# A change to a kernel

A Trainium2 kernel in raw Bass. Each change is traced through the code before it is run; then its result is given, and at the end why.

## The inputs

From the reference program:

~~~python
D_MODEL = 1024
BATCH = 1
SEQ = 1024
DEPTH = 1
GRID_W = 64
MEM_TOKENS = 256
MLSTM_HEADS = 4
MLSTM_QK_DIM = 64
MLSTM_V_DIM = 128
MLSTM_CHUNK = 64
MLSTM_CONV = 5
NA_HEADS = 8
NA_HEAD_DIM = 32
NA_WIN_ROWS = 8
NA_WIN_COLS = 16
MEM_HEADS = 4
MEM_HEAD_DIM = 64
N_BRANCH = 3
D_FF = 4 * D_MODEL
EPS = 1e-6
MLSTM_QK_W = MLSTM_HEADS * MLSTM_QK_DIM
MLSTM_V_W = MLSTM_HEADS * MLSTM_V_DIM
NA_W = NA_HEADS * NA_HEAD_DIM
MEM_W = MEM_HEADS * MEM_HEAD_DIM
IN_SPLITS = (2 * MLSTM_QK_W, MLSTM_V_W, MLSTM_V_W, 2 * MLSTM_HEADS, 2 * MLSTM_HEADS,
             3 * NA_W, MEM_W, N_BRANCH * D_MODEL)
D_IN = sum(IN_SPLITS)
A_DK = 128
A_DV = 128
A_HEADS = D_MODEL // (2 * A_DV)
CONV_K = 4
B_DK = 128
B_DV = 128
B_HEADS = D_MODEL // (2 * B_DV)
ROPE_BASE = 10000.0
CHUNK = 64
N_GROUPS = 8
EXPERTS_PER_GROUP = 8
N_EXPERTS = N_GROUPS * EXPERTS_PER_GROUP
TOP_K = 2
D_EXPERT = 256
A_QK = A_HEADS * A_DK
A_V = A_HEADS * A_DV
A_CONV = 2 * A_QK + A_V
B_QK = B_HEADS * B_DK
def setup_inputs(seed=0):
    out = dict(first_inputs(seed))
    for name, value in second_inputs(seed + 1).items():
        if name != "x":
            out[name + "_2"] = value
    return out
def setup_inputs(seed=0):
    import zlib
    import numpy as np
    out = dict(_drawn_inputs(seed))
    spreads = {}
    factors = {'conv_b': 4.02,
     'b_igate': 8.0,
     'g_na_q': 4.163,
     'g_na_k': 4.412,
     'rpb': 4.382,
     'g_mem': 4.277,
     'g_mem_q': 4.787,
     'g_mem_k': 6.107,
     'attn_norm_2': 3.197,
     'norm_a_2': 6.521,
     'norm_b_2': 8.0,
     'ffn_norm_2': 4.17,
     'final_norm_2': 2.868}
    for name, (base, spread) in spreads.items():
        noise = np.random.default_rng([zlib.crc32(name.encode()), seed]).standard_normal(out[name].shape)
        drawn = base * np.exp(spread * noise) if base else spread * noise
        out[name] = jnp.asarray(drawn.astype(out[name].dtype))
    for name, factor in factors.items():
        out[name] = (out[name] * factor).astype(out[name].dtype)
    return out
~~~

## The kernel

This version passes the check below. Parts that the changes do not touch are left out, as marked.

~~~python
from contextlib import ExitStack
import numpy as np
import concourse.bass as bass
from concourse import mybir
ALU = mybir.AluOpType
ACT = mybir.ActivationFunctionType
AX = mybir.AxisListType
F32 = mybir.dt.float32
I32 = mybir.dt.int32
U32 = mybir.dt.uint32
F32R = mybir.dt.float32r
P = 128
BANK = 512
D = 1024
S = 1024
KT = D // P
TT = S // P
MEM = 256
EPS = 1e-6
D_FF = 4096
M_HEADS, M_QK, M_V, M_CONV = 4, 64, 128, 5
NA_HEADS, NA_HD, GRID_W, WIN_R, WIN_C = 8, 32, 64, 8, 16
MEM_HEADS, MEM_HD = 4, 64
# ... lines 24 to 30 left out
        self.sem = ctx.enter_context(nc.semaphore(name))
# ... lines 32 to 41 left out
class Chip:
    def __init__(self, nc, ctx, io):
        self.nc, self.io, self.ctx = nc, io, ctx
        self.psum = ctx.enter_context(nc.psum_tensor("banks", [P, 8, BANK], F32))
        self.raw = ctx.enter_context(nc.sbuf_tensor("raw_weights", [P, KT, HALF], F32))
# ... lines 47 to 56 left out
    def bank(self, i, n=BANK, parts=P):
        return self.psum[0:parts, i, 0:n]
    def sb(self, mem, name, shape, dt=F32):
        return mem.enter_context(self.nc.sbuf_tensor(name, shape, dt))
    def sem(self, mem, name):
        return mem.enter_context(self.nc.semaphore(name))
# ... lines 63 to 102 left out
C_QK, C_V, C_O, C_NAQK, C_NAV, C_MEMKV = range(6)
# ... lines 104 to 132 left out
        def _(sp):
            load(sp, sizes[0::2])
        @block.scalar
        def _(act):
            load(act, sizes[1::2])
            act.wait_ge(c.consts_landed, 16 * c.n_consts)
# ... lines 139 to 154 left out
        normed = c.sem(mem, name + "_normed")
        transposed = c.sem(mem, name + "_transposed")
        copied = c.sem(mem, name + "_copied")
# ... lines 158 to 169 left out
        block = mem.enter_context(nc.Block())
# ... lines 171 to 187 left out
        def _(act):
            for i in range(n):
                x_there(act, i)
                if i >= 2:
                    act.wait_ge(squared, i - 1)
                nc.scalar.activation(junk[:, i % 2, :], tile(i), ACT.Square, accum_out=ss[:, i:i + 1]).then_inc(squared, 1)
        @block.gpsimd
        def _(pl):
            pool.then_wait(pl, nc.gpsimd.memset(half[:, :], -0.5))
            for i in range(n):
                pl.wait_ge(squared, i + 1)
                pool.then_wait(pl, nc.gpsimd.tensor_scalar(ms[:, i:i + 1], ss[:, i:i + 1], 1.0 / D, EPS, ALU.mult, ALU.add))
                nc.gpsimd.tensor_tensor(rstd[:, i:i + 1], ms[:, i:i + 1], half[:, :], ALU.pow).then_inc(rstd_ready, 1)
# ... lines 201 to 253 left out
        last = pe.matmul(out, acts[:, k, m * P:(m + 1) * P], w[:, k, :], start=(k == 0), stop=(k == kt - 1))
    return last
def mm_channels(pe, out, acts, t0, nt, w, c0, kt=KT):
    for k in range(kt):
        last = pe.matmul(out, w[:, k, c0:c0 + P], acts[:, k, t0:t0 + nt], start=(k == 0), stop=(k == kt - 1))
    return last
PASSES = ((0, 0), (0, 1), (1, 0))
def split_tokens(pe, bank, acts, pair, w, kt=KT):
# ... lines 262 to 268 left out
def split_channels(pe, out, acts, t0, nt, w, c0, kt=KT):
# ... lines 270 to 274 left out
def mlstm_inputs(c, hT, qk_raw, qkT, v_sb, og, row):
    nc = c.nc
    PAD = M_CONV // 2
# ... lines 278 to 281 left out
        copied = c.sem(mem, "in1_copied")
# ... lines 283 to 291 left out
        block = mem.enter_context(nc.Block())
        I, X, T1, DCUM, A, M = range(6)
        @block.sync
        def _(sp):
            c.load_chunks(sp, C_O + 1 + RING)
# ... lines 297 to 387 left out
def mlstm(c, qk_raw, qkT, v_sb, og, m_row, Pt, row, q_wide):
    nc = c.nc
    PAD = M_CONV // 2
    with ExitStack() as mem:
# ... lines 392 to 403 left out
        q_widened = c.sem(mem, "ml_q_widened")
# ... lines 405 to 407 left out
        exp_done = c.sem(mem, "ml_exp_done")
# ... lines 409 to 411 left out
        out_there = c.sem(mem, "ml_out_there")
        out_taken = c.sem(mem, "ml_out_taken")
# ... lines 414 to 418 left out
        I, X, T1, DCUM, A, M = range(6)
# ... lines 420 to 428 left out
        block = mem.enter_context(nc.Block())
# ... lines 430 to 533 left out
        def _(act):
            act.wait_ge(cols_copied, 1)
            def squares(h):
                for t in range(TT):
# ... lines 538 to 540 left out
                    s_act.done(nc.scalar.activation(junk[:, :], hs[:, t // 2, t % 2, h * M_V:(h + 1) * M_V], ACT.Square,
                                                    accum_out=ss[:, i:i + 1]))
# ... lines 543 to 559 left out
        def _(pl):
            s_pool.done(nc.gpsimd.memset(q_wide, 0.0))
            s_pool.then_wait(pl, nc.gpsimd.memset(half[:, :], -0.5))
            def widen(h):
                hp = M_QK * (h % 2)
# ... lines 565 to 569 left out
            for h in range(M_HEADS):
                for j in range(TT):
# ... lines 572 to 576 left out
                    at = w_at(1, j, j)
# ... lines 578 to 580 left out
                    at = w_at(0, j, j)
# ... lines 582 to 586 left out
def attention_inputs(c, hT, memT, naT, v_na, qmT, kmT, v_mem):
    nc = c.nc
    units = [(C_NAQK, hT, m, 512, NA_HD, naT, 0) for m in range(TT)]
# ... lines 590 to 593 left out
    with ExitStack() as mem:
# ... lines 595 to 605 left out
        normed = c.sem(mem, "at_normed")
        turned = c.sem(mem, "at_turned")
        turned_copied = c.sem(mem, "at_turned_copied")
        block = mem.enter_context(nc.Block())
        @block.sync
        def _(sp):
            c.load_chunks(sp, C_BRANCH + 1)
        @block.tensor
        def _(pe):
            def turn(i):
                w = units[i][3]
                pe.wait_ge(normed, i + 1)
                if i >= 2:
                    pe.wait_ge(turned_copied, i - 1)
# ... lines 620 to 622 left out
                last.then_inc(turned, 1)
# ... lines 624 to 634 left out
        def _(act):
            for i, (j, _, m, w, *_) in enumerate(units):
# ... lines 637 to 639 left out
                if i >= NR:
                    act.wait_ge(turned, i - NR + 1)
# ... lines 642 to 650 left out
        def _(pl):
            pool.then_wait(pl, nc.gpsimd.memset(half[:, :], -0.5))
            for i, (_, _, _, w, hd, *_) in enumerate(units):
                g = w // hd
                pl.wait_ge(summed, i + 1)
                pool.then_wait(pl, nc.gpsimd.tensor_scalar(ms[:, i, 0:g], ss[:, i, 0:g], 1.0 / hd, EPS, ALU.mult, ALU.add))
                nc.gpsimd.tensor_tensor(rstd[:, i, 0:g], ms[:, i, 0:g], half[:, :].to_broadcast([P, g]), ALU.pow).then_inc(rstd_ready, 1)
        @block.vector
        def _(dve):
            def copy(i):
                _, _, m, w, _, dst, gain = units[i]
                dve.wait_ge(turned, i + 1)
                nb = w // P
                nc.vector.tensor_tensor(dst[:, 0:nb, m * P:(m + 1) * P],
                                        c.bank(NB + i % 2)[:, 0:w].rearrange("p (a b) -> p a b", a=nb),
                                        c.k["g_heads"][:, gain:gain + nb].unsqueeze(2).to_broadcast([P, nb, P]),
                                        ALU.mult).then_inc(turned_copied, 1)
            for i, (j, _, m, w, hd, *_) in enumerate(units):
                g = w // hd
                dve.wait_ge(taken, i + 1)
                nc.vector.tensor_reduce(ss[:, i, 0:g], sq[:, i % NR, 0:w].rearrange("p (g d) -> p g d", d=hd),
                                        AX.X, ALU.add).then_inc(summed, 1)
                if i >= 2:
                    copy(i - 2)
                dve.wait_ge(rstd_ready, i + 1)
                for lo, hi, q in ((0, 256, j != C_MEMKV), (256, 512, False)):
                    if lo < w:
                        v = raw[:, i % NR, lo:hi].rearrange("p (g d) -> p g d", d=hd)
                        r = rstd[:, i, lo // hd:hi // hd].unsqueeze(2).to_broadcast([P, 256 // hd, hd])
                        ins = nc.vector.scalar_tensor_tensor(v, v, hd ** -0.5 if q else 1.0, r, ALU.mult, ALU.mult)
# ... lines 681 to 918 stand in the diff
    NB = 4
    with ExitStack() as mem:
        turned = c.sem(mem, name + "_turned")
        copied = c.sem(mem, name + "_copied")
        upper_taken = c.sem(mem, name + "_upper_taken")
        block = mem.enter_context(nc.Block())
        @block.tensor
        def _(pe):
            for i, (src, dst, m, w) in enumerate(units):
                if i >= NB:
                    pe.wait_ge(copied, i - NB + 1)
                for k in range(w // P):
                    last = nc.tensor.transpose(c.bank(i % NB)[:, k * P:(k + 1) * P], src[:, m, k * P:(k + 1) * P], c.k["ident"][:, :])
                last.then_inc(turned, 1)
        @block.vector
        def _(dve):
            for i, (src, dst, m, w) in enumerate(units):
                dve.wait_ge(turned, i + 1)
                to = dst[:, 0:w // P, m * P:(m + 1) * P]
                b = c.bank(i % NB)[:, 0:w].rearrange("p (a b) -> p a b", b=P)
                if upper is None:
                    nc.vector.tensor_copy(to, b).then_inc(copied, 1)
                else:
# ... lines 942 to 944 left out
                    take_lower(nc.vector, to, b, up).then_inc(copied, 1)
def gated_branches(c, whole, hT, branches, yT):
# ... lines 947 to 949 left out
    with ExitStack() as mem:
# ... lines 951 to 961 left out
        block = mem.enter_context(nc.Block())
# ... lines 963 to 989 left out
        def _(act):
            for i in range(len(parts)):
                act.wait_ge(gate_there, i + 1)
                if i % 4 == 3:
                    act.sem_inc(c.used, 1)
                if i >= 3:
                    act.wait_ge(multiplied, i - 2)
                nc.scalar.activation(gate[:, i % 3, :], c.bank(i % NB), ACT.Sigmoid).then_inc(gate_done, 1)
        @block.vector
        def _(dve):
# ... lines 1000 to 1004 left out
            for i, (n, b, ch, th) in enumerate(parts):
# ... lines 1006 to 1008 left out
                dst = y if b == 0 else prod[:, i % 2, :]
                if n_added >= 2:
                    dve.wait_ge(added, n_added - 1)
                nc.vector.tensor_tensor(dst, gate[:, i % 3, :], c.bank(NB + i % NB), ALU.mult).then_inc(multiplied, 1)
# ... lines 1013 to 1028 left out
        block = mem.enter_context(nc.Block())
        @block.sync
        def _(sp):
            if first_load is not None:
                sp.dma_start(x_sb[:, :, :], first_load.rearrange("(t p) n -> p t n", p=P)).then_inc(x_there, 16)
            c.load_chunks(sp, load_to)
# ... lines 1035 to 1072 left out
        block = mem.enter_context(nc.Block())
        QUARTERS = D_FF // D
        @block.sync
        def _(sp):
            c.load_chunks(sp, C_IN2 + 2)
# ... lines 1078 to 1138 left out
        block = mem.enter_context(nc.Block())
        @block.sync
        def _(sp):
            sp.dma_start(dram.rearrange("(t p) n -> p t n", p=P), sb_ap).then_inc(stored, 16)
            sp.wait_ge(stored, 16)
def delta_inputs(c, hT, qkv, gate, small, ss, conv):
    nc = c.nc
    PAD = A_CONV_K - 1
# ... lines 1147 to 1150 left out
        zeroed = c.sem(mem, "di_zeroed")
# ... lines 1152 to 1155 left out
        copied = c.sem(mem, "di_copied")
# ... lines 1157 to 1159 left out
        turned = c.sem(mem, "di_turned")
        turned_copied = c.sem(mem, "di_turned_copied")
        squared = c.sem(mem, "di_squared")
        junk = c.sb(mem, "di_junk", [P, G_DIM])
        block = mem.enter_context(nc.Block())
        NB = 4
        @block.sync
        def _(sp):
            c.load_chunks(sp, C_IN2 + 9)
# ... lines 1169 to 1211 left out
                last = nc.tensor.transpose(c.bank(g % NB)[:, m * 8:(m + 1) * 8], small_T[:, m * P:(m + 1) * P], c.k["ident"][0:8, 0:8])
# ... lines 1213 to 1261 left out
            def copy(ch):
                for g in range(2):
                    b = 2 * ch + g
                    dve.wait_ge(turned, b + 1)
                    nc.vector.tensor_copy(qkv[:, 4 * g:4 * g + 4, ch * P:(ch + 1) * P],
                                          c.bank(NB + b % 4).rearrange("p (a b) -> p a b", a=4)).then_inc(turned_copied, 1)
# ... lines 1268 to 1302 left out
GROUPS = 2
GW = 2 * G_DIM
def delta_rule(c, qkv, o, small, ss, scratch):
    nc = c.nc
    H, C = A_HEADS, TT
    with ExitStack() as mem:
# ... lines 1309 to 1312 left out
        qd, decT, attnT, AT, M, X, T, U = (scratch[:, i, :] for i in range(8))
# ... lines 1314 to 1327 left out
        A = Steps(nc, mem, "dr_act_steps")
# ... lines 1329 to 1334 left out
        block = mem.enter_context(nc.Block())
# ... lines 1336 to 1361 left out
                        last = nc.tensor.transpose(head(c.bank(i), h), head(src, h), c.k["ident"][:, :])
# ... lines 1363 to 1377 left out
                        last = nc.tensor.transpose(head(c.bank(2 + gr), h), head(cols(U, gr), h), c.k["ident"][:, :])
# ... lines 1379 to 1556 left out
def retention_inputs(c, hT, q, k, v, gate, tables):
# ... lines 1558 to 1560 left out
    GROUPS = TT // 2
# ... lines 1562 to 1566 left out
        turned = c.sem(mem, "ri_rotated")
        V = Steps(nc, mem, "ri_dve_steps")
        block = mem.enter_context(nc.Block())
        def place(t, i):
            n, m = i // GROUPS % 2, i % GROUPS
            return t[:, 2 * m:2 * m + 2, n * HALF:(n + 1) * HALF]
        def bank(i):
            return c.bank(i % NB).rearrange("p (t n) -> p t n", t=2)
        @block.sync
        def _(sp):
            sp.dma_start(cos[:, :, :], c.io["t_cos"]).then_inc(tables_there, 16)
            sp.dma_start(sin[:, :, :], c.io["t_sin"]).then_inc(tables_there, 16)
            c.load_chunks(sp, C_OUT2 + 1)
        @block.tensor
        def _(pe):
            for i in range(8 * GROUPS):
                j = C_IN2 + 8 + i // GROUPS
                if i % GROUPS == 0:
                    c.wait_split(pe, j)
                if i >= NB:
                    pe.wait_ge(taken, i - NB + 1)
                split_tokens(nc.tensor, c.bank(i % NB), hT, i % GROUPS, c.parts(j)).then_inc(product, 1)
# ... lines 1589 to 1633 left out
        def _(act):
            act.wait_ge(taken, 6 * GROUPS)
            for i in range(6 * GROUPS, 8 * GROUPS):
                act.wait_ge(product, i + 1)
                chunk_used(act, i)
                nc.scalar.activation(place(gate, i), bank(i), ACT.Silu).then_inc(taken, 1)
# ... lines 1640 to 1657 left out
        block = mem.enter_context(nc.Block())
        @block.sync
        def _(sp):
            sp.dma_start(decay[:, :, :], c.io["t_decay"]).then_inc(s["decay"], 16)
# ... lines 1662 to 1684 left out
                        last = nc.tensor.transpose(head(c.bank(i), h), head(src[:, m, :], h), c.k["ident"][:, :])
# ... lines 1686 to 1724 left out
            def finish(m):
                dve.wait_ge(s["ors"], m + 1)
                for h in range(H):
                    ins = nc.vector.scalar_tensor_tensor(head(o[:, m, :], h), head(c.bank(4 + m % 2), h), ors[:, m, h:h + 1],
                                                         head(o[:, m, :], h), ALU.mult, ALU.mult)
                ins.then_inc(s["o_done"], 1)
# ... lines 1731 to 1760 left out
        io = self.c.io
        pick = slice(expert, expert + 1) if isinstance(expert, int) else bass.ds(expert, 1)
        for dst, w in ((self.gate, "w_gate_2"), (self.up, "w_up_2")):
# ... lines 1764 to 1767 left out
        src = self.c.io["w_down_2"][pick, :, :].rearrange("e (k p) n -> p (e k) n", p=P)
# ... lines 1769 to 1772 left out
def route(c, hT, experts, weights, of_token, to_pick, overflow):
    nc = c.nc
    with ExitStack() as mem:
        def t(name, *shape, dt=F32):
            return c.sb(mem, "ro_" + name, [P, *shape], dt)
        E, NG, PG = N_EXPERTS, N_GROUPS, PER_GROUP
# ... lines 1779 to 1786 left out
        M = t("M", TT, E)
# ... lines 1788 to 1790 left out
        rank, place, place2, slotf = (t(n, TT, 2) for n in ("rank", "place", "place2", "slotf"))
# ... lines 1792 to 1812 left out
        block = mem.enter_context(nc.Block())
        @block.sync
        def _(sp):
            sp.wait_ge(logits_there, 2)
            experts.load(sp, 0, 0)
# ... lines 1818 to 1839 left out
            nc.tensor.matmul(c.bank(6)[0:1, 0:P], ovexp[:, :], c.k["ident"][:, :], start=True, stop=True).then_inc(ovrow_there, 1)
# ... lines 1841 to 1948 left out
        at = c.sb(mem, "ex_at", [P, 2], U32)
# ... lines 1950 to 1959 left out
        turned = c.sem(mem, "ex_x_turned")
# ... lines 1961 to 1972 left out
        block = mem.enter_context(nc.Block())
# ... lines 1974 to 2053 left out
            def turn(p, q, n):
                if later(p):
                    pe.wait_ge(xT_ready, p * 2)
                pe.wait_ge(x_there[q], n * 16 + 16)
                pe.sem_inc(passed_pe, 1)
                for k in range(KT):
                    last = nc.tensor.transpose(c.bank(k // 4)[:, k % 4 * P:(k % 4 + 1) * P], xg[:, q, k * P:(k + 1) * P], c.k["ident"][:, :])
                last.then_inc(turned, 1)
# ... lines 2062 to 2070 left out
                    last = nc.tensor.transpose(c.bank(3)[:, f * P:(f + 1) * P], h[:, f * P:(f + 1) * P], c.k["ident"][:, :])
# ... lines 2072 to 2151 left out
def combine(c, x_sb, y_rows, weights, out):
    nc = c.nc
    with ExitStack() as mem:
# ... lines 2155 to 2164 left out
        normed = c.sem(mem, "co_normed")
        stored = c.sem(mem, "co_stored")
        block = mem.enter_context(nc.Block())
        @block.gpsimd
        def _(pl):
            G.then_wait(pl, nc.gpsimd.memset(half[:, :], -0.5))
            for m in range(TT):
                pl.wait_ge(squared, m + 1)
                G.then_wait(pl, nc.gpsimd.tensor_scalar(rstd[:, m:m + 1], ss[:, m:m + 1], 1.0 / D, EPS, ALU.mult, ALU.add))
                nc.gpsimd.tensor_tensor(rstd[:, m:m + 1], rstd[:, m:m + 1], half[:, :], ALU.pow).then_inc(rstd_ready, 1)
        @block.vector
        def _(dve):
            def norm(m):
                dve.wait_ge(rstd_ready, m + 1)
                x = x_sb[:, m, :]
                nc.vector.scalar_tensor_tensor(x, x, rstd[:, m:m + 1], c.k["final_norm"][:, :], ALU.mult, ALU.mult).then_inc(normed, 1)
# ... lines 2181 to 2191 left out
        def _(act):
            for m in range(TT):
                act.wait_ge(summed, 2 * m + 2)
                if m >= 2:
                    act.wait_ge(squared, m - 1)
                nc.scalar.activation(junk[:, m % 2, :], x_sb[:, m, :], ACT.Square, accum_out=ss[:, m:m + 1]).then_inc(squared, 1)
        @block.sync
        def _(sp):
            for m in range(TT):
                sp.dma_start(g[:, m, :, :], y_rows[2 * m * P:2 * (m + 1) * P, :].rearrange("(p k) n -> p k n", k=2)).then_inc(rows_there[m], 16)
            for m in range(TT):
                sp.wait_ge(normed, m + 1)
                sp.dma_start(out[0, m * P:(m + 1) * P, :], x_sb[:, m, :]).then_inc(stored, 16)
            sp.wait_ge(stored, 16 * TT)
# ... lines 2206 to 2210 left out
        def _(pl):
            start = 0
            for i in range(1, len(ids) + 1):
                if i == len(ids) or ids[i] != ids[i - 1] + 1:
                    pl.sem_clear(range(ids[start], ids[i - 1] + 1))
                    start = i
def build(nc, io, out):
    with ExitStack() as ctx:
# ... lines 2219 to 2222 left out
        flat = x_sb[:, :, :].rearrange("p t n -> p (t n)")
# ... lines 2224 to 2228 left out
        hnT = flat[:, 4 * S:6 * S].rearrange("p (k n) -> p k n", k=2)
        hcT = flat[:, 6 * S:8 * S].rearrange("p (k n) -> p k n", k=2)
        with ExitStack() as b1:
            hT = c.sb(b1, "hT", [P, KT, S])
            with ExitStack() as rg:
                c.ring = c.sb(rg, "weight_ring", [P, RING, KT, BANK])
                with ExitStack() as ml:
# ... lines 2236 to 2239 left out
                    tiles += [(mem_rows[i * P:(i + 1) * P, :], c.k["g_mem"], memT, i * P) for i in range(MEM // P)]
                    norm_transpose(c, "n1", tiles, RING, source="dram")
                    qk_raw = c.sb(ml, "qk_raw", [P, 4, S + M_CONV - 1])
                    v_sb = c.sb(ml, "v_m", [P, TT, M_HEADS, M_V + 1])
                    og = c.sb(ml, "og", [P, TT, BANK])
                    m_row = c.sb(ml, "ml_m_row", [8, S])
                    Pt = c.sb(ml, "ml_weights", [P, TT * (TT + 1) * P])
                    def row(i):
                        return m_row[:, :] if i == 5 else Pt[0:8, i * S:(i + 1) * S]
                    mlstm_inputs(c, hT, qk_raw, hmT, v_sb, og, row)
                    mlstm(c, qk_raw, hmT, v_sb, og, m_row, Pt, row, hcT)
                with ExitStack() as at:
                    load_consts(c, at, [("g_heads", [P, 8])])
                    naT = c.sb(at, "naT", [P, 4, S])
                    v_na = c.sb(at, "v_na", [P, TT, 256])
# ... lines 2255 to 2267 stand in the diff
        parts = ctx.enter_context(ExitStack())
        h_parts = part_places(parts, "2")
        with ExitStack() as n2:
            load_consts(c, n2, [("g_ffn_row", [P, D])])
            tiles = [(x_sb[:, i, :], c.k["g_ffn_row"][:, :], h_parts[1], i * P) for i in range(TT)]
            norm_transpose(c, "n2", tiles, 0, upper=h_parts[0], then_split=C_FFN)
        with ExitStack() as ff:
            u_parts = [c.sb(ff, "uT_" + part, [P, KT, S])[:, :, :] for part in ("upper", "lower")]
            ffn(c, h_parts, x_sb, u_parts)
        recycle_semaphores(c)
        second = ctx.enter_context(ExitStack())
        load_consts(c, second, [
# ... lines 2280 to 2296 left out
        with ExitStack() as rt:
            q, k, v = (c.sb(rt, "rt_" + n, [P, TT, BANK]) for n in "qkv")
            with ExitStack() as tb:
                tables = c.sb(tb, "t_cos", [P, TT, P]), c.sb(tb, "t_sin", [P, TT, P])
# ... lines 2301 to 2367 left out
    return np.ascontiguousarray(np.asarray(g).reshape(tiles, P).T)
def rows(g):
    g = np.asarray(g).reshape(1, -1)
    return np.ascontiguousarray(np.repeat(g, P, axis=0))
def head_gains(a):
    names = ("g_na_q", "g_na_k", "g_mem_q", "g_mem_k")
# ... lines 2374 to 2398 stand in the diff
    from concourse.bass_utils import run_bass_kernel_spmd
    a = {k: np.asarray(v) for k, v in inputs.items()}
    arrays = host_constants()
    for name in ("x", "mem"):
        arrays[name] = a[name]
    for name in ("w_in", "w_proj_mlstm", "w_proj_na", "w_mem_kv", "w_proj_mem", "w_out", "w_up", "w_down",
# ... lines 2405 to 2434 left out
    feeds, io = {}, {}
    for name, v in arrays.items():
        v = np.ascontiguousarray(v)
        feeds["in_" + name] = v
        io[name] = nc.dram_tensor("in_" + name, v.shape, mybir.dt.from_np(v.dtype), kind="ExternalInput").ap()
# ... lines 2440 to 2443 left out
~~~

## The check

Each version is built for the chip and then run in the instruction-level simulator with its race detector on. The run must end, and the outputs must be finite and agree with the reference within bounds. A version can fail by a data race, a semaphore race, a deadlock, NaN or inf, wrong values, a read of memory that it has not written, or a refusal by the build. The simulator fills memory that was never written with NaN and refuses most reads of bytes that still belong to an earlier tile.

## Change 1, to the kernel above

~~~diff
--- before.py
+++ after.py
@@ -681,238 +681,204 @@
                 ins.then_inc(normed, 1)
             copy(n - 2)
             copy(n - 1)
-def window_tiles(t):
-    rows_n = S // GRID_W
-    lo = min(max(2 * t - WIN_R // 2, 0), rows_n - WIN_R)
-    hi = min(max(2 * t + 1 - WIN_R // 2, 0), rows_n - WIN_R) + WIN_R
-    return lo // 2, (hi + 1) // 2
-NA_WIDE = 5 * P
-NA_EDGE = [0, 1, TT - 2, TT - 1]
-NA_TABLE = NA_WIDE + len(NA_EDGE) * 4 * P
+def window_row(r):
+    return min(max(r - WIN_R // 2, 0), S // GRID_W - WIN_R)
+WINDOW = WIN_R * GRID_W
+NA_EDGE = (2 * WIN_R - 1) * GRID_W
+NA_TABLE = NA_EDGE + WINDOW
 def bias_at(t):
-    return NA_WIDE + NA_EDGE.index(t) * 4 * P if t in NA_EDGE else 0
-def neighbourhood(c, naT, v_na, h_tok, q_wide):
+    first, second = (window_row(r) - r + WIN_R - 1 for r in (2 * t, 2 * t + 1))
+    return NA_EDGE if first == second else first * GRID_W
+def attention(c, naT, v_na, qmT, kmT, v_mem, hnT, hcT, tables):
     nc = c.nc
-    units = [(h, t) for h in range(NA_HEADS) for t in range(TT)]
+    units = [("mem", t, hp) for t in range(TT) for hp in range(2)]
+    units += [("na", t, 2 * g + x) for g in range(2) for t in range(TT) for x in range(2)]
     n = len(units)
-    NS = 4
+    NS, NP, NT, MK = 3, 6, 2, MEM // P
+    banks_before = [0]
+    rounds_before = [0]
+    for kind, _, hp in units:
+        banks_before.append(banks_before[-1] + (1 if kind == "mem" else 2))
+        rounds_before.append(rounds_before[-1] + (1 if kind == "mem" or hp % 2 else 0))
+    round_of_bank = [rounds_before[u] for u in range(n) for _ in range(banks_before[u + 1] - banks_before[u])]
     with ExitStack() as mem:
-        bias = c.sb(mem, "na_bias", [P, 2, NA_TABLE])
-        sc = c.sb(mem, "na_scores", [P, NS, NA_WIDE])
-        pT = c.sb(mem, "na_pT", [P, 2, NA_WIDE])
-        mx = c.sb(mem, "na_max", [P, n])
-        nmx = c.sb(mem, "na_negmax", [P, n])
-        den = c.sb(mem, "na_den", [P, n])
-        rden = c.sb(mem, "na_rden", [P, n])
-        bias_there = [c.sem(mem, f"na_bias_there_{i}") for i in range(2)]
-        zeroed = c.sem(mem, "na_zeroed")
-        q_widened = c.sem(mem, "na_q_widened")
-        scores = c.sem(mem, "na_scores_there")
-        biased = c.sem(mem, "na_biased")
-        max_ready = c.sem(mem, "na_max_ready")
-        exp_done = c.sem(mem, "na_exp_done")
-        turned = c.sem(mem, "na_turned")
-        turned_copied = c.sem(mem, "na_turned_copied")
-        out_there = c.sem(mem, "na_out_there")
-        rden_ready = c.sem(mem, "na_rden_ready")
-        out_taken = c.sem(mem, "na_out_taken")
+        v_odd = c.sb(mem, "at_v_odd", [P, TT - 1, 256])
+        sc = c.sb(mem, "at_scores", [P, NS, 2, WINDOW])
+        pT = c.sb(mem, "at_pT", [P, NP, BANK])
+        mx = c.sb(mem, "at_max", [P, n, 2])
+        nmx = c.sb(mem, "at_negmax", [P, n, 2])
+        den = c.sb(mem, "at_den", [P, n, 2])
+        rden = c.sb(mem, "at_rden", [P, n, 2])
+        odd_there = c.sem(mem, "at_v_odd_there")
+        bias_there = [c.sem(mem, f"at_bias_there_{i}") for i in range(len(tables))]
+        scores = c.sem(mem, "at_scores_there")
+        biased = c.sem(mem, "at_biased")
+        max_ready = c.sem(mem, "at_max_ready")
+        exp_done = c.sem(mem, "at_exp_done")
+        rden_ready = c.sem(mem, "at_rden_ready")
+        normed = c.sem(mem, "at_normed")
+        turned = c.sem(mem, "at_p_turned")
+        copied = c.sem(mem, "at_p_copied")
+        out_there = c.sem(mem, "at_out_there")
+        out_taken = c.sem(mem, "at_out_taken")
         block = mem.enter_context(nc.Block())
-        def pair(i):
-            return c.psum[:, 2 * i:2 * i + 2, :].rearrange("p b n -> p (b n)")
-        @block.gpsimd
-        def _(pl):
-            nc.gpsimd.memset(q_wide, 0.0).then_inc(zeroed, 1)
-            pl.wait_ge(zeroed, 1)
-            for h in range(NA_HEADS):
-                hp = NA_HD * (h % 4)
-                if h >= 4:
-                    pl.wait_ge(scores, TT * (h - 3))
-                nc.gpsimd.tensor_copy(q_wide[hp:hp + NA_HD, h % 4, :], naT[hp:hp + NA_HD, h // 4, :]).then_inc(q_widened, 1)
-                pl.wait_ge(q_widened, h + 1)
+        def place(head):
+            return head % len(tables)
+        def na_before(u):
+            return sum(kind == "na" for kind, _, _ in units[:u])
+        def out_bank(r):
+            return 6 + r % 2
         @block.sync
         def _(sp):
-            for h in range(NA_HEADS):
-                if h >= 2:
-                    sp.wait_ge(biased, TT * (h - 1))
-                sp.dma_start(bias[:, h % 2, :], c.io["na_bias"][h]).then_inc(bias_there[h % 2], 16)
+            sp.dma_start(v_odd[0:64, :, :], v_na[64:P, 0:TT - 1, :]).then_inc(odd_there, 16)
+            sp.dma_start(v_odd[64:P, :, :], v_na[0:64, 1:TT, :]).then_inc(odd_there, 16)
+            for head in range(NA_HEADS):
+                if head >= len(tables):
+                    earlier = head - len(tables)
+                    last = units.index(("na", TT - 1, earlier // 2))
+                    sp.wait_ge(biased, 2 * na_before(last) + earlier % 2 + 1)
+                sp.dma_start(tables[place(head)], c.io["na_bias"][head]).then_inc(bias_there[place(head)], 16)
         @block.tensor
         def _(pe):
-            def score(i):
-                h, t = units[i]
-                k0, k1 = window_tiles(t)
-                if t == 0:
-                    pe.wait_ge(q_widened, h + 1)
+            def score(u):
+                kind, t, hp = units[u]
+                if u >= 2:
+                    pe.wait_ge(max_ready if units[u - 2][0] == "na" else exp_done, u - 1)
+                b = 2 * (u % 2)
+                for j in range(2):
+                    if kind == "mem":
+                        rows = slice(MEM_HD * j, MEM_HD * (j + 1))
+                        last = nc.tensor.matmul(c.bank(b + j, MEM), qmT[rows, hp, t * P:(t + 1) * P], kmT[rows, hp, :], start=True, stop=True)
+                        continue
+                    lo = NA_HD * ((2 * hp + j) % 4)
+                    rows = slice(lo, lo + NA_HD)
+                    for e in range(2):
+                        at = t * P + e * GRID_W
+                        k0 = window_row(2 * t + e) * GRID_W
+                        last = nc.tensor.matmul(c.psum[e * GRID_W:(e + 1) * GRID_W, b + j, :], naT[rows, hp // 2, at:at + GRID_W],
+                                                naT[rows, 2 + hp // 2, k0:k0 + WINDOW], start=True, stop=True,
+                                                tile_position=(lo, e * GRID_W))
+                last.then_inc(scores, 1)
+            def turn(u):
+                pe.wait_ge(normed, u + 1)
+                for i in range(banks_before[u], banks_before[u + 1]):
+                    if i >= NT:
+                        pe.wait_ge(copied, i - NT + 1)
+                    for k in range(4):
+                        if units[u][0] == "mem":
+                            p = sc[:, u % NS, k // MK, k % MK * P:(k % MK + 1) * P]
+                        else:
+                            p = sc[:, u % NS, i - banks_before[u], k * P:(k + 1) * P]
+                        last = nc.tensor.transpose(c.bank(4 + i % NT)[:, k * P:(k + 1) * P], p, c.k["ident"][:, :])
+                    last.then_inc(turned, 1)
+            def values(u):
+                kind, t, hp = units[u]
+                if rounds_before[u + 1] == rounds_before[u]:
+                    return
+                r = rounds_before[u]
+                pe.wait_ge(copied, banks_before[u + 1])
+                if r >= 2:
+                    pe.wait_ge(out_taken, r - 1)
+                if kind == "mem":
+                    for k in range(MK):
+                        for j in range(2):
+                            at = (MK * j + k) * P
+                            head = 2 * hp + j
+                            last = nc.tensor.matmul(c.psum[MEM_HD * j:MEM_HD * (j + 1), out_bank(r), 0:P],
+                                                    v_mem[:, k, head * MEM_HD:(head + 1) * MEM_HD],
+                                                    pT[:, banks_before[u] % NP, at:at + P], start=(k == 0), stop=(k == MK - 1))
+                else:
+                    if r == 2 * TT:
+                        pe.wait_ge(odd_there, 32)
+                    for e in range(2):
+                        row = window_row(2 * t + e)
+                        v = v_odd if row % 2 else v_na
+                        for k in range(4):
+                            for j in range(4):
+                                head = hp // 2 * 4 + j
+                                i = banks_before[u - 1] + j
+                                at = e * GRID_W
+                                last = nc.tensor.matmul(c.psum[NA_HD * j:NA_HD * (j + 1), out_bank(r), at:at + GRID_W],
+                                                        v[:, row // 2 + k, head * NA_HD:(head + 1) * NA_HD],
+                                                        pT[:, i % NP, k * P + e * GRID_W:k * P + (e + 1) * GRID_W],
+                                                        start=(k == 0), stop=(k == 3), tile_position=(0, NA_HD * j))
+                last.then_inc(out_there, 1)
+            score(0)
+            for i in range(n + 2):
+                if i + 1 < n:
+                    score(i + 1)
+                if 1 <= i <= n:
+                    turn(i - 1)
                 if i >= 2:
-                    pe.wait_ge(biased, i - 1)
-                keys = (k1 - k0) * P
-                for lo in range(0, keys, BANK):
-                    hi = min(lo + BANK, keys)
-                    last = nc.tensor.matmul(pair(i % 2)[:, lo:hi], q_wide[:, h % 4, t * P:(t + 1) * P],
-                                            naT[:, 2 + h // 4, k0 * P + lo:k0 * P + hi], start=True, stop=True)
-                last.then_inc(scores, 1)
-            def turn(i):
-                h, t = units[i]
-                k0, k1 = window_tiles(t)
-                pe.wait_ge(exp_done, i + 1)
-                if i >= 2:
-                    pe.wait_ge(out_taken, i - 1)
-                for k in range(k1 - k0):
-                    last = nc.tensor.transpose(pair(2 + i % 2)[:, k * P:(k + 1) * P], sc[:, i % NS, k * P:(k + 1) * P], c.k["ident"][:, :])
-                last.then_inc(turned, 1)
-            def values(i):
-                h, t = units[i]
-                k0, k1 = window_tiles(t)
-                pe.wait_ge(turned_copied, i + 1)
-                for k in range(k1 - k0):
-                    last = nc.tensor.matmul(pair(2 + i % 2)[:, 768:768 + NA_HD], pT[:, i % 2, k * P:(k + 1) * P],
-                                            v_na[:, k0 + k, h * NA_HD:(h + 1) * NA_HD], start=(k == 0), stop=(k == k1 - k0 - 1))
-                last.then_inc(out_there, 1)
+                    values(i - 2)
+        @block.vector
+        def _(dve):
+            def maximum(u):
+                kind, t, hp = units[u]
+                dve.wait_ge(scores, u + 1)
+                b = 2 * (u % 2)
+                if kind == "mem":
+                    nc.vector.tensor_reduce(nmx[:, u, :], c.psum[:, b:b + 2, 0:MEM], AX.X, ALU.max, negate=True).then_inc(max_ready, 1)
+                    return
+                if u >= NS:
+                    dve.wait_ge(turned, banks_before[u - NS + 1])
+                at = bias_at(t)
+                for j in range(2):
+                    head = 2 * hp + j
+                    if t == 0:
+                        dve.wait_ge(bias_there[place(head)], 16 * (head // len(tables) + 1))
+                    nc.vector.tensor_tensor_reduce(sc[:, u % NS, j, :], c.bank(b + j), tables[place(head)][:, at:at + WINDOW],
+                                                   1.0, -3.0e38, ALU.add, ALU.max, mx[:, u, j:j + 1]).then_inc(biased, 1)
+                dve.wait_ge(biased, 2 * na_before(u + 1))
+                nc.vector.tensor_scalar(nmx[:, u, :], mx[:, u, :], -1.0, None, ALU.mult).then_inc(max_ready, 1)
+            def normalise(u):
+                w = MEM if units[u][0] == "mem" else WINDOW
+                dve.wait_ge(exp_done, u + 1)
+                nc.vector.reciprocal(rden[:, u, :], den[:, u, :]).then_inc(rden_ready, 1)
+                dve.wait_ge(rden_ready, u + 1)
+                for j in range(2):
+                    p = sc[:, u % NS, j, 0:w]
+                    ins = nc.vector.tensor_scalar(p, p, rden[:, u, j:j + 1], None, ALU.mult)
+                ins.then_inc(normed, 1)
+            def take(u):
+                kind, t, hp = units[u]
+                if rounds_before[u + 1] == rounds_before[u]:
+                    return
+                r = rounds_before[u]
+                dve.wait_ge(out_there, r + 1)
+                dst = hcT[:, hp, t * P:(t + 1) * P] if kind == "mem" else hnT[:, hp // 2, t * P:(t + 1) * P]
+                nc.vector.tensor_copy(dst, c.bank(out_bank(r), P)).then_inc(out_taken, 1)
             for i in range(n + 3):
                 if i < n:
-                    score(i)
-                if 2 <= i < n + 2:
-                    turn(i - 2)
+                    maximum(i)
+                if 1 <= i <= n:
+                    normalise(i - 1)
                 if i >= 3:
-                    values(i - 3)
-        @block.vector
-        def _(dve):
-            def finish(i):
-                h, t = units[i]
-                dve.wait_ge(exp_done, i + 1)
-                nc.vector.reciprocal(rden[:, i:i + 1], den[:, i:i + 1]).then_inc(rden_ready, 1)
-                dve.wait_ge(rden_ready, i + 1)
-                dve.wait_ge(out_there, i + 1)
-                nc.vector.tensor_scalar(h_tok[:, t, h * NA_HD:(h + 1) * NA_HD], pair(2 + i % 2)[:, 768:768 + NA_HD],
-                                        rden[:, i:i + 1], None, ALU.mult).then_inc(out_taken, 1)
-            for i, (h, t) in enumerate(units):
-                k0, k1 = window_tiles(t)
-                w, at = (k1 - k0) * P, bias_at(t)
-                if t == 0:
-                    dve.wait_ge(bias_there[h % 2], 16 * (h // 2 + 1))
-                dve.wait_ge(scores, i + 1)
-                if i >= NS:
-                    dve.wait_ge(turned, i - NS + 1)
-                nc.vector.tensor_tensor_reduce(sc[:, i % NS, 0:w], pair(i % 2)[:, 0:w], bias[:, h % 2, at:at + w],
-                                               1.0, -3.0e38, ALU.add, ALU.max, mx[:, i:i + 1]).then_inc(biased, 1)
-                dve.wait_ge(biased, i + 1)
-                nc.vector.tensor_scalar(nmx[:, i:i + 1], mx[:, i:i + 1], -1.0, None, ALU.mult).then_inc(max_ready, 1)
-                if i >= 3:
-                    finish(i - 3)
-            for i in range(n - 3, n):
-                finish(i)
+                    take(i - 3)
         @block.scalar
         def _(act):
-            def copy(i):
-                k0, k1 = window_tiles(units[i][1])
-                w = (k1 - k0) * P
-                act.wait_ge(turned, i + 1)
-                if i >= 2:
-                    act.wait_ge(out_there, i - 1)
-                nc.scalar.activation(pT[:, i % 2, 0:w], pair(2 + i % 2)[:, 0:w], ACT.Copy).then_inc(turned_copied, 1)
-            for i, (h, t) in enumerate(units):
-                k0, k1 = window_tiles(t)
-                w = (k1 - k0) * P
-                act.wait_ge(max_ready, i + 1)
-                nc.scalar.activation(sc[:, i % NS, 0:w], sc[:, i % NS, 0:w], ACT.Exp, bias=nmx[:, i:i + 1],
-                                     accum_out=den[:, i:i + 1]).then_inc(exp_done, 1)
-                if i >= 2:
-                    copy(i - 2)
-            copy(n - 2)
-            copy(n - 1)
-def memory_attention(c, qmT, kmT, v_mem, h_tok, q_wide):
-    nc = c.nc
-    MK = MEM // P
-    with ExitStack() as mem:
-        pr = c.sb(mem, "me_p", [P, 2, MEM_HEADS, MEM])
-        pT = c.sb(mem, "me_pT", [P, 2, MEM_HEADS * MEM])
-        nmx = c.sb(mem, "me_negmax", [P, TT, MEM_HEADS])
-        den = c.sb(mem, "me_den", [P, TT, MEM_HEADS])
-        rden = c.sb(mem, "me_rden", [P, TT, MEM_HEADS])
-        scores = c.sem(mem, "me_scores_there")
-        zeroed = c.sem(mem, "me_zeroed")
-        q_widened = c.sem(mem, "me_q_widened")
-        max_ready = c.sem(mem, "me_max_ready")
-        exp_done = c.sem(mem, "me_exp_done")
-        turned = c.sem(mem, "me_turned")
-        turned_copied = c.sem(mem, "me_turned_copied")
-        out_there = c.sem(mem, "me_out_there")
-        rden_ready = c.sem(mem, "me_rden_ready")
-        out_taken = c.sem(mem, "me_out_taken")
-        block = mem.enter_context(nc.Block())
-        def pair(i):
-            return c.psum[:, 2 * i:2 * i + 2, :].rearrange("p b n -> p (b n)")
-        @block.tensor
-        def _(pe):
-            for i in range(TT + 1):
-                if i < TT:
-                    if i >= 2:
-                        pe.wait_ge(exp_done, MEM_HEADS * (i - 1))
-                    else:
-                        pe.wait_ge(q_widened, MEM_HEADS)
-                        pe.wait_ge(zeroed, MEM_HEADS)
-                    for h in range(MEM_HEADS):
-                        last = nc.tensor.matmul(pair(i % 2)[:, h * MEM:(h + 1) * MEM], q_wide[:, h, i * P:(i + 1) * P],
-                                                kmT[:, h // 2, :], start=True, stop=True)
-                    last.then_inc(scores, 1)
+            def exps(u):
+                kind = units[u][0]
+                act.wait_ge(max_ready, u + 1)
+                if kind == "mem" and u >= NS:
+                    act.wait_ge(turned, banks_before[u - NS + 1])
+                for j in range(2):
+                    w = MEM if kind == "mem" else WINDOW
+                    p = sc[:, u % NS, j, 0:w]
+                    src = c.bank(2 * (u % 2) + j, MEM) if kind == "mem" else p
+                    ins = nc.scalar.activation(p, src, ACT.Exp, bias=nmx[:, u, j:j + 1], accum_out=den[:, u, j:j + 1])
+                ins.then_inc(exp_done, 1)
+            def copies(u):
+                for i in range(banks_before[u], banks_before[u + 1]):
+                    act.wait_ge(turned, i + 1)
+                    if i >= NP:
+                        act.wait_ge(out_there, round_of_bank[i - NP] + 1)
+                    nc.scalar.activation(pT[:, i % NP, :], c.bank(4 + i % NT), ACT.Copy).then_inc(copied, 1)
+            for i in range(n + 1):
+                if i < n:
+                    exps(i)
                 if i:
-                    u = i - 1
-                    pe.wait_ge(exp_done, MEM_HEADS * i)
-                    if u:
-                        pe.wait_ge(turned_copied, u)
-                    for h in range(MEM_HEADS):
-                        for k in range(MK):
-                            at = (h * MK + k) * P
-                            last = nc.tensor.transpose(pair(2)[:, at:at + P], pr[:, u % 2, h, k * P:(k + 1) * P], c.k["ident"][:, :])
-                    last.then_inc(turned, 1)
-                    pe.wait_ge(turned_copied, u + 1)
-                    if u >= 2:
-                        pe.wait_ge(out_taken, u - 1)
-                    for h in range(MEM_HEADS):
-                        for k in range(MK):
-                            at = (h * MK + k) * P
-                            last = nc.tensor.matmul(c.bank(6 + u % 2)[:, h * MEM_HD:(h + 1) * MEM_HD], pT[:, u % 2, at:at + P],
-                                                    v_mem[:, k, h * MEM_HD:(h + 1) * MEM_HD], start=(k == 0), stop=(k == MK - 1))
-                    last.then_inc(out_there, 1)
-        @block.vector
-        def _(dve):
-            for h in range(MEM_HEADS):
-                other = MEM_HD * (1 - h % 2)
-                nc.vector.memset(q_wide[other:other + MEM_HD, h, :], 0.0).then_inc(zeroed, 1)
-            for i in range(TT + 1):
-                if i < TT:
-                    dve.wait_ge(scores, i + 1)
-                    nc.vector.tensor_reduce(nmx[:, i, :], pair(i % 2).rearrange("p (h k) -> p h k", k=MEM), AX.X, ALU.max,
-                                            negate=True).then_inc(max_ready, 1)
-                if i:
-                    u = i - 1
-                    dve.wait_ge(exp_done, MEM_HEADS * i)
-                    nc.vector.reciprocal(rden[:, u, :], den[:, u, :]).then_inc(rden_ready, 1)
-                    dve.wait_ge(rden_ready, i)
-                    dve.wait_ge(out_there, i)
-                    nc.vector.tensor_tensor(h_tok[:, u, :].rearrange("p (h d) -> p h d", d=MEM_HD),
-                                            c.bank(6 + u % 2)[:, 0:256].rearrange("p (h d) -> p h d", d=MEM_HD),
-                                            rden[:, u, :].unsqueeze(2).to_broadcast([P, MEM_HEADS, MEM_HD]),
-                                            ALU.mult).then_inc(out_taken, 1)
-        @block.scalar
-        def _(act):
-            for h in range(MEM_HEADS):
-                hp = MEM_HD * (h % 2)
-                nc.scalar.activation(q_wide[hp:hp + MEM_HD, h, :], qmT[hp:hp + MEM_HD, h // 2, :], ACT.Copy).then_inc(q_widened, 1)
-            for i in range(TT + 1):
-                if i < TT:
-                    act.wait_ge(max_ready, i + 1)
-                    if i >= 2:
-                        act.wait_ge(turned, i - 1)
-                    for h in range(MEM_HEADS):
-                        nc.scalar.activation(pr[:, i % 2, h, :], pair(i % 2)[:, h * MEM:(h + 1) * MEM], ACT.Exp,
-                                             bias=nmx[:, i, h:h + 1],
-                                             accum_out=den[:, i, h:h + 1]).then_inc(exp_done, 1)
-                if i:
-                    u = i - 1
-                    act.wait_ge(turned, i)
-                    if u >= 2:
-                        act.wait_ge(out_there, u - 1)
-                    nc.scalar.activation(pT[:, u % 2, :], pair(2), ACT.Copy).then_inc(turned_copied, 1)
+                    copies(i - 1)
 def transpose_tokens(c, name, pairs, upper=None):
     nc = c.nc
     units = [(src, dst, m, w) for src, dst, w in pairs for m in range(TT)]
@@ -2255,13 +2221,11 @@
                     qmT = c.sb(at, "qmT", [P, 2, S])
                     kmT = c.sb(at, "kmT", [P, 2, MEM])
                     v_mem = c.sb(at, "v_mem", [P, MEM // P, 256])
-                    na_tok = c.sb(at, "na_tok", [P, TT, 256])
-                    me_tok = c.sb(at, "me_tok", [P, TT, 256])
                     attention_inputs(c, hT, memT, naT, v_na, qmT, kmT, v_mem)
-                    q_wide = flat[:, 4 * S:8 * S].rearrange("p (k n) -> p k n", k=4)
-                    neighbourhood(c, naT, v_na, na_tok, q_wide)
-                    memory_attention(c, qmT, kmT, v_mem, me_tok, q_wide)
-                    transpose_tokens(c, "tr1", [(na_tok, hnT, 256), (me_tok, hcT, 256)])
+                    ring = c.ring[:, :, :, :].rearrange("p r k n -> p (r k n)")
+                    tables = [ring[:, i * NA_TABLE:(i + 1) * NA_TABLE] for i in range(5)]
+                    tables.append(c.sb(at, "na_bias", [P, NA_TABLE])[:, :])
+                    attention(c, naT, v_na, qmT, kmT, v_mem, hnT, hcT, tables)
             h_parts = part_places(b1, "1")
             gated_branches(c, hT, h_parts, [(hmT, io["w_proj_mlstm"]), (hnT, io["w_proj_na"]), (hcT, io["w_proj_mem"])], hT)
             project_add(c, "out1", h_parts, C_OUT, x_sb, C_FFN + 1, first_load=x_rows, whole=hT)
@@ -2374,25 +2338,17 @@
     cols = [np.tile(a[n][0], P // a[n].shape[1]) for n in names for _ in range(2)]
     return np.ascontiguousarray(np.stack(cols, axis=1))
 def window_bias(rpb):
-    rows_n = S // GRID_W
     flat = rpb.reshape(NA_HEADS, -1)
     outside = flat.shape[1]
     flat = np.concatenate([flat, np.full((NA_HEADS, 1), -1.0e30, np.float32)], axis=1)
-    index = np.full((P, NA_TABLE), outside, np.int64)
-    p = np.arange(P)
-    col = p % GRID_W
-    c0 = np.clip(col - WIN_C // 2, 0, GRID_W - WIN_C)
-    for t in [2] + NA_EDGE:
-        k0, k1 = window_tiles(t)
-        row = 2 * t + p // GRID_W
-        r0 = np.clip(row - WIN_R // 2, 0, rows_n - WIN_R)
-        key = k0 * P + np.arange((k1 - k0) * P)
-        krow, kcol = key // GRID_W, key % GRID_W
-        inside = ((krow[None] >= r0[:, None]) & (krow[None] < r0[:, None] + WIN_R)
-                  & (kcol[None] >= c0[:, None]) & (kcol[None] < c0[:, None] + WIN_C))
-        at = (krow[None] - row[:, None] + WIN_R - 1) * (2 * WIN_C - 1) + kcol[None] - col[:, None] + WIN_C - 1
-        b = bias_at(t)
-        index[:, b:b + len(key)] = np.where(inside, at, outside)
+    p = np.arange(P)[:, None]
+    col, odd = p % GRID_W, p // GRID_W
+    first = np.clip(col - WIN_C // 2, 0, GRID_W - WIN_C)
+    at = np.arange(NA_TABLE)[None]
+    key = at % GRID_W
+    off = np.where(at < NA_EDGE, at // GRID_W - odd, (at - NA_EDGE) // GRID_W + WIN_R // 2 - 1)
+    inside = (off >= 0) & (key >= first) & (key < first + WIN_C)
+    index = np.where(inside, off * (2 * WIN_C - 1) + key - col + WIN_C - 1, outside)
     return np.ascontiguousarray(flat[:, index])
 def kernel(**inputs):
     import concourse.bacc as bacc
~~~

### Trace

1. Hunks.
- 681: `window_row`, `NA_EDGE` = 960, `NA_TABLE` = 1472, new `bias_at`.
- `neighbourhood` and `memory_attention` merge into `attention`: 16 mem units, then 32 na units; `sc` has 3 slots, `pT` 6 slots; new `v_odd`; scores in banks 0-3, transposes in banks 4-5, outputs in banks 6-7; tiled matmuls; GpSimd widening removed.
- 2255: `na_tok`, `me_tok`, `q_wide`, `tr1` removed; five tables alias `c.ring`, the sixth is new.
- 2374: `window_bias` rebuilt for the new table.

2. Counters. `banks_before[u]` = u for u ≤ 16, then 16 + 2(u−16), ending at 80. `rounds_before[u]` = u up to 16; unit 16 (hp 0) adds 0, unit 17 adds 1. So `rounds_before[16]` = `rounds_before[17]` = 16, `[18]` = 17, ending at 32. `round_of_bank` gives 16 for banks 16-19.

3. Score bank reuse. `score(u)` waits for u−1 on `max_ready` if unit u−2 is na, otherwise on `exp_done`. For mem, the readers are the DVE reduce and then the ACT exps, which wait `max_ready`; `exp_done` covers both. For na, `max_ready` follows `dve.wait_ge(biased, 2 * na_before(u + 1))`, so both bank reads are complete. At u=16 and 17 the earlier unit is mem, and `exp_done` is used. At u=18, `max_ready` ≥ 17 covers unit 16.

4. Row tiles and banks. The Trainium skill page "PSUM — Partial Sum Buffer" states that different row tiles must not write one bank at once, while column tiles may.
- Mem scores: rows 0-63 write bank b, rows 64-127 write bank b+1.
- Na scores: rows `lo` write bank b+j, both e in the same row tile at column positions 0 and 64. `lo` is 0, 32 for even hp and 64, 96 for odd hp.
- Unit 16 uses banks 0, 1; unit 17 uses banks 2, 3; unit 18 returns to bank 0 with row 0 after a wait.
- Mem units always put row 0 in bank b and row 64 in bank b+1; unit 16 changes bank 1 to row 32 behind the `exp_done` wait.
No bank receives two row tiles unordered. Tile positions equal the start partitions: (lo, e·64) for scores, (0, 32j) for values.

5. Accumulation groups. Mem values: j=0 writes partitions 0-63, j=1 partitions 64-127, different quadrants, so the interleaved `start` flags do not clear each other. Na values: each j owns one quadrant; the e=0 group (k 0..3) ends before e=1 starts. The e=1 start clears bits only; columns 0-63 keep their data and take no further accumulation. `take` reads columns 0:128, all written.

6. `sc` slots. Writes of slot u%3 wait `turned` ≥ `banks_before[u-NS+1]`: on ACT for mem, on DVE for na. At u=16 that is `banks_before[14]` = 14, the transposes of unit 13, which used slot 1. At u=19 it is `banks_before[17]` = 18, both banks of unit 16. The chain inside a unit is `biased`, `max_ready`, `exp_done`, `rden_ready`, `normed`. `exp_done` and `normed` ride on the second of two instructions; the PSUM page calls the ACT and DVE queues strict FIFO, and the two write disjoint j slices. Mem transposes read `[k // 2, 0:256]`, all written by the exps.

7. Banks 4-5 and `pT`. The transpose into index i waits `copied` ≥ i−1, the copy of i−2 in the same bank. The copy waits `turned` ≥ i+1 and, for i ≥ 6, `out_there` ≥ `round_of_bank[i-6]`+1. At i=22 that is round 16, so `out_there` ≥ 17, given by `values(17)`. `values(17)` reads indices `banks_before[16]`+j = 16..19, heads 0..3 in order, after `copied` ≥ 20. Four distinct slots out of six.

8. Deadlock? PE trip i issues score(i+1), turn(i−1), values(i−2).
- `copies(19)` (indices 22, 23) needs `values(17)`, issued in PE trip 19, before `turn(19)` in trip 20.
- `copies(20)` (24, 25) needs round 16 for index 18, 19: met. `copies(21)` (26, 27) needs round 17 = `values(19)`, trip 21, before `turn(21)` in trip 22.
- ACT order: exps(i), copies(i−1). `turn(i−1)` needs `normed` ≥ i, from DVE trip i after `maximum(i)`, which needs score(i) from PE trip i−1 and `turned` of unit i−3 from PE trip i−2.
- `score(i+1)` needs `exp_done` ≥ i (mem): exps(i−1) follows copies(i−3), needing turn(i−3) from trip i−2.
- For na, `turn(u)` needs copies of unit u−1, ACT trip u, after exps(u), which needs `maximum(u)`: available.
- `take(i−3)` needs values from PE trip i−1. `values(19)`, r=17, needs `out_taken` ≥ 16, take(15). `values(17)` waits `odd_there` 32, as r == 16.
No cycle appears.

9. Table reloads. Heads 6, 7 go to places 0, 1. `last` = index of ("na", 7, 0) = 30, `na_before(30)` = 14, wait `biased` ≥ 29 and 30: the last reads of heads 0 and 1. The readers are unit 33 (t=0, hp 3), waiting `bias_there` ≥ 32. Each wait value has one DMA in flight.

10. Bias values. t=0: offsets 7 and 6, `first`·64 = 448, odd rows subtract 1. t=2: both 3, so the edge block with off = k+3. t=6: r=12 gives 8−12+7 = 3, r=13 gives 8−13+7 = 2, at = 192. t=7: 1 and 0, at = 64. t=1: 5, 4. Largest slice outside the edge block ends at 448+512 = 960. Largest off 14. `v_odd[:, m]` holds tokens 128m+64 onward; largest odd row 7 gives index 3+3 = 6 < 7. Largest even row 8 gives 7 < 8. Key columns reach 512+512 = 1024.

11. Ring aliasing. `attention_inputs` runs `c.load_chunks(sp, C_BRANCH + 1)`, and `C_BRANCH` follows the six names 0..5. Could a chunk DMA into the ring still be in flight when the table DMAs write ring elements 0..7359? The next user, `gated_branches`, is called after the `rg` scope closes, so a ring-held chunk would be useless there; a separate `c.raw` exists. The body of `load_chunks` and `RING` are left out. Five tables need 7360 of RING·4096 elements, so RING ≥ 2 suffices. Ring reads by PE in the earlier block feed waits completed within that block.

12. Space and aliases. Added: `v_odd` 7 KiB, `sc` 12, `pT` 12, table 5.75, about 38 KiB with statistics. The old peak: tokens 16, bias 21, `sc` 10, `pT` 5, about 53 KiB. Use falls. `hnT` and `hcT` are fully written by `take`; the location of `memT` is not printed, and it is read only in the earlier block.

13. Weighing. No printed line yields a certain fault. The riskiest new accesses are the table DMAs into the ring, resting on unprinted loader lines, and the tiled matmuls sharing banks, closed by the bank-per-row-tile choice and `pe.wait_ge(max_ready if ... else exp_done, u - 1)`. The forecast is a pass, with a residual chance of a race report or a build refusal.

Verdict before the run: it passes the check (chance of passing: 62 in 100).

### Result

The version passed the check. It also gave the right result on a Trainium2 chip.

## Why change 1 passed

A near version failed with a data race:

~~~text
PsumBankConflict: PSUM bank conflict (core 0): PE WRITE(banks) and the earlier DVE READ(banks) both use PSUM bank 7, partitions 0-31, and nothing orders them: the earlier instruction is DVE instruction #514 and engine PE is only synchronized with DVE instructions through #513.
Prior Instruction I-4328 : DVE TensorCopy wait:S[at_out_there]>=1 out=[dt.float32@x_set+6144:[[8192, 128], [1, 128]]] in=[dt.float32@banks_set+3584:[[4096, 128], [1, 128]]]  update:S[at_out_taken]++1
[cut]
~~~

From that version to this one:

~~~diff
--- before.py
+++ after.py
@@ -695,5 +695,5 @@
     units += [("na", t, 2 * g + x) for g in range(2) for t in range(TT) for x in range(2)]
     n = len(units)
-    NS, NP, NT, MK = 3, 6, 3, MEM // P
+    NS, NP, NT, MK = 3, 6, 2, MEM // P
     banks_before = [0]
     rounds_before = [0]
@@ -727,6 +727,6 @@
         def na_before(u):
             return sum(kind == "na" for kind, _, _ in units[:u])
-        def region(r):
-            return slice(r % 4 * P, (r % 4 + 1) * P)
+        def out_bank(r):
+            return 6 + r % 2
         @block.sync
         def _(sp):
@@ -778,6 +778,6 @@
                 r = rounds_before[u]
                 pe.wait_ge(copied, banks_before[u + 1])
-                if r >= 4:
-                    pe.wait_ge(out_taken, r - 3)
+                if r >= 2:
+                    pe.wait_ge(out_taken, r - 1)
                 if kind == "mem":
                     for k in range(MK):
@@ -785,5 +785,5 @@
                             at = (MK * j + k) * P
                             head = 2 * hp + j
-                            last = nc.tensor.matmul(c.psum[MEM_HD * j:MEM_HD * (j + 1), 7, region(r)],
+                            last = nc.tensor.matmul(c.psum[MEM_HD * j:MEM_HD * (j + 1), out_bank(r), 0:P],
                                                     v_mem[:, k, head * MEM_HD:(head + 1) * MEM_HD],
                                                     pT[:, banks_before[u] % NP, at:at + P], start=(k == 0), stop=(k == MK - 1))
@@ -798,6 +798,6 @@
                                 head = hp // 2 * 4 + j
                                 i = banks_before[u - 1] + j
-                                at = r % 4 * P + e * GRID_W
-                                last = nc.tensor.matmul(c.psum[NA_HD * j:NA_HD * (j + 1), 7, at:at + GRID_W],
+                                at = e * GRID_W
+                                last = nc.tensor.matmul(c.psum[NA_HD * j:NA_HD * (j + 1), out_bank(r), at:at + GRID_W],
                                                         v[:, row // 2 + k, head * NA_HD:(head + 1) * NA_HD],
                                                         pT[:, i % NP, k * P + e * GRID_W:k * P + (e + 1) * GRID_W],
@@ -848,5 +848,5 @@
                 dve.wait_ge(out_there, r + 1)
                 dst = hcT[:, hp, t * P:(t + 1) * P] if kind == "mem" else hnT[:, hp // 2, t * P:(t + 1) * P]
-                nc.vector.tensor_copy(dst, c.bank(7)[:, region(r)]).then_inc(out_taken, 1)
+                nc.vector.tensor_copy(dst, c.bank(out_bank(r), P)).then_inc(out_taken, 1)
             for i in range(n + 3):
                 if i < n:
~~~

The change passed the check, and it also gave the right result on a chip. The fragile place is the output accumulator, which PE writes in `values` while DVE empties the previous round in `take`.

The near version kept every round in bank 7 and rotated four 128-column regions, `region(r)`, waiting only `out_taken, r - 3` from r = 4. Rounds 1 to 3 had no wait on `out_taken`. The message shows DVE's first `TensorCopy` (`at_out_there>=1`, offset 3584 = 7 × 512, round 0) unordered against a PE write to bank 7, partitions 0-31. That write is likely round 1's first matmul into columns 128:256.

The rule comes from the Trainium skill, "PSUM — Partial Sum Buffer": two engines on one bank and quadrant collide even at different addresses, so the guard goes by bank. The message agrees.

This version gives `out_bank(r)` = `6 + r % 2`. Round r+1 writes the other bank while `take` reads round r. Round r reuses a bank only after `pe.wait_ge(out_taken, r - 1)`, the completed copy of round r−2: round 2 waits for 1, round 31 for 30. `dve.wait_ge(out_there, r + 1)` orders the read after the write. With `NT` = 2 the transposes stay in banks 4 and 5, which frees bank 6.

The trace in hindsight. No step decided it fully. Steps 3, 6 and 7 closed the score banks, `sc` slots and `pT` slots. The output banks were never tested as a bank conflict: step 8 cites `out_taken` ≥ 16 only for progress.

Step 4 holds in "No bank receives two row tiles unordered", though it checked rows only for the scores. `score(17)` writes bank 2 from rows 64-95 after `score(15)` wrote it from rows 0-63, ordered by `exp_done` ≥ 16, so scores hold; the transposes and the value matmuls read all 128 partitions, so banks 4 to 7 receive no separate row tiles.

Step 11 rested on the left-out `load_chunks` and `RING`, step 12 on the unprinted `memT`. The pass settles the ring aliasing and the build's acceptance of the tiled matmuls.

To carry over. When a change has PE write new results into PSUM while DVE or ACT still reads earlier ones, check that consecutive rounds use different banks and that the wait before a bank's reuse counts the finished read of that bank; separate columns within one bank and quadrant do not keep two engines apart.
